# A change to a kernel

A Trainium2 kernel in Tile. Each change is traced through the code before it is run; then its result is given, and at the end why.

## The inputs

From the reference program:

~~~python
D_MODEL = 1024
BATCH = 1
SEQ = 512
DEPTH = 2
N_BRANCH = 4
MIX_W = D_MODEL // N_BRANCH
HEAD_DIM = 64
CONV_A_K = 31
NA_HEADS = MIX_W // HEAD_DIM
NA_ROWS = 8
NA_COLS = 16
GRID_W = 64
DIL_HEADS = MIX_W // HEAD_DIM
DIL_PAIRS = ((128, 1), (512, 4), (2048, 16))
SWA_Q_HEADS = MIX_W // HEAD_DIM
SWA_KV_HEADS = SWA_Q_HEADS // 2
SWA_WINDOW = 128
Q_BLOCK = 128
ROPE_THETA = 500000.0
ROPE_DIMS = HEAD_DIM // 4
D_FF = 2816
FFN_CONV_K = 3
EPS = 1e-6
NEG_INF = -1e30
IN_SIZES = (
    N_BRANCH * D_MODEL,
    2 * MIX_W,
    3 * NA_HEADS * HEAD_DIM,
    3 * DIL_HEADS * HEAD_DIM,
    SWA_Q_HEADS * HEAD_DIM,
    2 * SWA_KV_HEADS * HEAD_DIM,
)
N_IN = sum(IN_SIZES)
IN_SPLITS = [int(s) for s in np.cumsum(IN_SIZES)[:-1]]
kernel_name = 'hybrid_gated_parallel_encoder'
_drawn_inputs = setup_inputs
def setup_inputs(seed: int = 0) -> dict:
    key = jax.random.key(seed)
    ks = jax.random.split(key, 24)
    f32 = jnp.float32
    def nrm(k, shape, scale):
        return jax.random.normal(k, shape, f32) * scale
    def gain(k, shape):
        return 1.0 + 0.02 * jax.random.normal(k, shape, f32)
    return {
        'x': nrm(ks[0], (BATCH, SEQ, D_MODEL), 1.0),
        'g_mix': gain(ks[1], (DEPTH, D_MODEL)),
        'w_in': nrm(ks[2], (DEPTH, D_MODEL, N_IN), D_MODEL ** -0.5),
        'gate_b': nrm(ks[3], (DEPTH, N_BRANCH, D_MODEL), 0.01),
        'a_conv_w': nrm(ks[4], (DEPTH, CONV_A_K, MIX_W), CONV_A_K ** -0.5),
        'a_conv_b': nrm(ks[5], (DEPTH, MIX_W), 0.01),
        'a_ln_g': gain(ks[6], (DEPTH, MIX_W)),
        'a_ln_b': nrm(ks[7], (DEPTH, MIX_W), 0.01),
        'na_qn': gain(ks[8], (DEPTH, HEAD_DIM)),
        'na_kn': gain(ks[9], (DEPTH, HEAD_DIM)),
        'na_rpb': nrm(ks[10], (DEPTH, NA_HEADS, 2 * NA_ROWS - 1, 2 * NA_COLS - 1), 0.1),
        'dil_qn': gain(ks[11], (DEPTH, HEAD_DIM)),
        'dil_kn': gain(ks[12], (DEPTH, HEAD_DIM)),
        'swa_qn': gain(ks[13], (DEPTH, HEAD_DIM)),
        'swa_kn': gain(ks[14], (DEPTH, HEAD_DIM)),
        'swa_sink': nrm(ks[15], (DEPTH, SWA_Q_HEADS), 1.0),
        'w_branch': nrm(ks[16], (DEPTH, N_BRANCH, MIX_W, D_MODEL), MIX_W ** -0.5),
        'w_out': nrm(ks[17], (DEPTH, D_MODEL, D_MODEL), D_MODEL ** -0.5),
        'g_ffn': gain(ks[18], (DEPTH, D_MODEL)),
        'w_up': nrm(ks[19], (DEPTH, D_MODEL, 2 * D_FF), D_MODEL ** -0.5),
        'ffn_conv_w': nrm(ks[20], (DEPTH, FFN_CONV_K, 2 * D_FF), FFN_CONV_K ** -0.5),
        'ffn_conv_b': nrm(ks[21], (DEPTH, 2 * D_FF), 0.01),
        'w_down': nrm(ks[22], (DEPTH, D_FF, D_MODEL), D_FF ** -0.5),
    }
def setup_inputs(seed=0):
    import zlib
    import numpy as np
    out = dict(_drawn_inputs(seed))
    spreads = {}
    factors = {'g_mix': 4.214,
     'gate_b': 8.0,
     'a_conv_b': 5.786,
     'a_ln_g': 4.534,
     'a_ln_b': 8.0,
     'na_qn': 8.0,
     'na_kn': 8.0,
     'na_rpb': 5.194,
     'dil_qn': 8.0,
     'dil_kn': 8.0,
     'swa_qn': 8.0,
     'swa_kn': 8.0,
     'swa_sink': 8.0,
     'g_ffn': 2.801,
     'ffn_conv_b': 5.59}
    for name, (base, spread) in spreads.items():
        noise = np.random.default_rng([zlib.crc32(name.encode()), seed]).standard_normal(out[name].shape)
        drawn = base * np.exp(spread * noise) if base else spread * noise
        out[name] = __import__('jax').numpy.asarray(drawn.astype(out[name].dtype))
    for name, factor in factors.items():
        out[name] = (out[name] * factor).astype(out[name].dtype)
    return out
~~~

## The kernel

This version passes the check below. Parts that the changes do not touch are left out, as marked.

~~~python
from contextlib import ExitStack
from itertools import chain
import numpy as np
import concourse.bass as bass
from concourse import mybir
F32 = mybir.dt.float32
F32R = mybir.dt.float32r
I32 = mybir.dt.int32
AF = mybir.ActivationFunctionType
ALU = mybir.AluOpType
AX = mybir.AxisListType
PSUM = bass.MemoryType.PSUM
P = 128
L = 2
D = 1024
S = 512
KT = D // P
NB = S // P
# ... lines 19 to 22 left out
SEVEN = (2, 3, 4, 5, 6, 7)
def up_steps():
    whole = lambda g: [('whole', 2 * g + i, s) for i in range(2) for s in range(2)]
    slots = {}
    for i, g in enumerate(SEVEN):
        for n, at in (('A11', 0), ('S3', 4), ('A22', 6), ('S2', 8), ('A12', 9), ('S1', 10), ('S4', 12)):
            slots[7 * i + at] = ('seven', g, n)
    steps = [w for g in range(SEVEN[0]) for w in whole(g)]
    after = [w for g in range(SEVEN[-1] + 1, NP2) for w in whole(g)]
    own = [slots[t] for t in sorted(slots)]
    late = [('held',) + w[1:] for w in after[:2]]
    own = own[:-4] + late[:1] + own[-4:-1] + late[1:] + own[-1:]
    return steps[:-2] + own[:1] + steps[-2:] + own[1:] + [('free',) + w[1:] for w in after[:2]] + after[2:]
UP_STEPS = up_steps()
GATE_STEPS = [('ga', 'A11'), ('ga', 'A12'), ('gb', 'A11'), ('gb', 'A12'), ('ga', 'S3'), ('ga', 'A22'), ('gb', 'S3'),
              ('gb', 'A22'), ('ga', 'S2'), ('ga', 'S1'), ('gb', 'S2'), ('gb', 'S1'), ('ga', 'S4'), ('gb', 'S4')]
MIX = (0, 1, 4, 5, 2, 3, 6, 7)
EARLY = (15, 16, 17, 18, 19, 20)
EPS = 1e-6
BIG = 1e30
EB = 4
LAG = 3
FIRST = 4000
_PAR = {}
_npar = 0
for _n, _w in (('g_mix', 8), ('g_ffn', 8), ('gate_b', 32), ('a_conv_w', 62), ('a_conv_b', 2), ('ln_g', 2),
# ... lines 49 to 52 left out
C_ID, C_ONE, C_COS, C_SIN, C_DIL, C_SWA = 0, 128, 136, 200, 264, 1160
NCST = 1544
NRES = C_DIL
WARM = 18
PHASE = 24
PHASES = [tuple(range(j, min(j + 2, NP2))) for j in range(0, NP2, 2)]
ORDER = (1, 2, 3, 0)
COL_A, COL_NA, COL_DIL, COL_SWA = 4096, 4608, 5376, 6144
def weight_units():
# ... lines 62 to 69 left out
    for n in ORDER[:3]:
        for d in range(8):
            units.append(('in_d', n * D + d * P, 1024))
# ... lines 73 to 78 left out
    for g in range(NP2):
        if g in SEVEN:
# ... lines 81 to 89 left out
def pack_weights(w_in, w_branch, w_out, w_up, w_down):
    out = np.empty((L, WLEN), np.float32)
    for l in range(L):
        off = 0
        for kind, a, n in UNITS:
# ... lines 95 to 103 left out
            elif kind == 'quarter':
                g, r, c = a
                if g in ('ga', 'gb'):
                    src = w_in[l][:, ORDER[3] * D:(ORDER[3] + 1) * D].reshape(4, 2, P, 2, 2, 2, P)
# ... lines 108 to 175 left out
class Trunk:
# ... lines 177 to 180 left out
    def weights(self, upto, ahead=3000, parts=1, queue=None):
        nc = self.nc
        while self.w_emitted < min(upto, len(self.w_list)):
# ... lines 184 to 189 left out
            with self.tc.high_priority(offset=ahead):
                self.w_fast = (self.w_fast + 1) % 4 if n == 0 else 0
                if n == 0 and self.w_fast in (3, 0):
                    raw = self.fp.tile([P, 1024], F32, name="w_raw", tag="w_more", bufs=2)
                else:
                    raw = self.wpool.tile([P, 1024], F32, name="w_raw", tag="w_raw", bufs=2)
                hi = self.wpool.tile([P, 1024], F32R, name="w_hi", tag="w_hi", bufs=3)
                lo = self.wpool.tile([P, 1024], F32R, name="w_lo", tag="w_lo", bufs=3)
                src = pieces()
                n = sum(p.shape[1] for p in src)
                if len(src) == 1:
                    cut = [slice(i * n // parts, (i + 1) * n // parts) for i in range(parts)]
# ... lines 202 to 206 left out
                for i in range(parts):
                    s = slice(i * n // parts, (i + 1) * n // parts)
                    w = nc.scalar.activation(hi[:, s], raw[:, s], AF.Copy)
                    self.first_hi = self.first_hi or w
                    nc.vector.tensor_tensor(lo[:, s], raw[:, s], hi[:, s].bitcast(F32), ALU.subtract)
            self.w_ready.append((hi, lo))
# ... lines 213 to 217 left out
    def mm(self):
        return self.psum.tile([P, 512], F32, name="mm", tag="mm", bufs=4)
    def aux(self):
        return self.psum.tile([P, 512], F32, name="aux", tag="aux", bufs=4)
    def prod(self, ps, wh, wl, xh, xl, start, stop):
        mm = self.nc.tensor.matmul
        mm(ps, lhsT=wh, rhs=xh, start=start, stop=False)
        mm(ps, lhsT=wh, rhs=xl, start=False, stop=False)
        self.last_mm = mm(ps, lhsT=wl, rhs=xh, start=False, stop=stop)
# ... lines 227 to 233 left out
        return self.tc.high_priority(offset=FIRST)
    def block(self, ps):
        hi, lo = self.unit()
        for k in range(KT):
            s = slice(k * P, (k + 1) * P)
            self.prod(ps, hi[:, s], lo[:, s], self.Xh[k], self.Xl[k], k == 0, k == KT - 1)
            if k == KT // 2 - 1:
                self.tick()
    def rsqrt(self, pool, x, shape, y):
        self.newton(x, pool.tile(shape, I32, name="rs_i", tag="rs_i", bufs=2),
                    pool.tile(shape, F32, name="rs_q", tag="rs_q", bufs=2), y)
    def newton(self, x, ii, q, y):
        v = self.nc.vector
        v.tensor_single_scalar(ii, x.bitcast(I32), 1, ALU.logical_shift_right)
        v.tensor_scalar(y.bitcast(I32), ii, -1.0, float(0x5f3759df), ALU.mult, ALU.add)
        for _ in range(3):
            v.scalar_tensor_tensor(q, y, -0.5, y, ALU.mult, ALU.mult)
            v.tensor_tensor(q, q, x, ALU.mult)
            v.scalar_tensor_tensor(y, q, 1.5, y, ALU.add, ALU.mult)
    def par(self, name, i, rows=slice(None)):
        c = _PAR[name] + i
        return self.prm[rows, c:c + 1]
    def start_norm(self, g):
        self.gains = lambda d: self.par(g, d)
        self.sqacc = self.norm.tile([P, S + PHASE], F32, name="sqacc", tag="RB", bufs=1)[:, :S]
        self.Xh, self.Xl = [], []
    def norm_tile(self, d, xn, pool, lead=False):
        nc = self.nc
        g = self.gains(d)
        xh = self.xpool.tile([P, S], F32R, name=f"xh{d}", tag=f"xh{d}", bufs=1)
        xl = self.xpool.tile([P, S], F32R, name=f"xl{d}", tag=f"xl{d}", bufs=1)
        if lead:
            nc.vector.tensor_scalar(xh[:, :256], xn[:, :256], g, None, ALU.mult)
            nc.scalar.activation(xh[:, 256:], xn[:, 256:], AF.Copy, scale=g)
        else:
            nc.scalar.activation(xh, xn, AF.Copy, scale=g)
        nc.vector.scalar_tensor_tensor(xl, xn, g, xh.bitcast(F32), ALU.mult, ALU.subtract)
        self.Xh.append(xh)
        self.Xl.append(xl)
        if d == 0:
            with self.tc.issue_after(self.first_hi.ins):
                nc.scalar.activation(self.sqacc, xn, AF.Square)
        else:
            sq = pool.tile([P, S], F32, name="sq", tag=self.sq_tag, bufs=2)
            nc.scalar.activation(sq, xn, AF.Square)
            nc.vector.tensor_tensor(self.sqacc, self.sqacc, sq, ALU.add)
    def broadcast_norm(self):
        nc = self.nc
# ... lines 282 to 302 stand in the diff
        nc = self.nc
        sqacc = self.sqacc
        self.rstd = self.norm.tile([P, NB], F32, name="rstd", tag="rstd", bufs=2)
        rstd = self.rstd
        def work():
            for _ in range(delay):
                yield
            ps = self.mm()
            for b in range(NB):
                nc.tensor.matmul(ps[:, b:b + 1], lhsT=sqacc[:, b * P:(b + 1) * P],
                                 rhs=self.cst[:, C_ONE:C_ONE + 1], start=True, stop=True)
            with self.first():
                v = self.norm.tile([P, NB], F32, name="ms", tag="ms", bufs=2)
                nc.vector.tensor_scalar(v, ps[:, 0:NB], 1.0 / D, EPS, ALU.mult, ALU.add)
                self.rsqrt(self.norm, v, [P, NB], rstd)
            row = self.dram.tile([S], F32, name="row", tag="row", bufs=2)
            nc.gpsimd.dma_start(row.rearrange("(p b) -> p b", p=P), rstd)
            for _ in range(mid):
                yield
            raw = self.scratch()
            nc.gpsimd.dma_start(raw, row.unsqueeze(0).broadcast_to([P, S]))
            for _ in range(later):
                yield
            self.RB = self.norm.tile([P, S + PHASE], F32, name="RB", tag="RB", bufs=1)[:, :S]
            nc.scalar.activation(self.RB.rearrange("q (b p) -> q b p", b=NB),
                                 raw.rearrange("q (p b) -> q b p", b=NB), AF.Copy)
            yield
        self.side.append(work())
    def glu(self):
        nc = self.nc
        for j in range(2):
# ... lines 334 to 336 left out
            ps = self.mm()
            self.block(ps)
            t = self.gp.tile([P, S], F32, name="t1", tag="t1", bufs=2)
            nc.vector.tensor_tensor(t, ps, self.RB, ALU.mult)
            th = self.gp.tile([P, S], F32, name="th", tag="th", bufs=3)
            nc.scalar.activation(th, t, AF.Tanh, scale=0.5)
            self.tick()
            ps = self.mm()
            self.block(ps)
            a = self.gp.tile([P, S], F32, name="t1", tag="t1", bufs=2)
            nc.vector.scalar_tensor_tensor(a, ps, 0.5, self.RB, ALU.mult, ALU.mult)
# ... lines 348 to 350 left out
    def conv(self):
# ... lines 352 to 354 left out
        for j in range(2):
            u = self.glu_u[j]
            acc = self.gp.tile([P, 542], F32, name="cv", tag="cv", bufs=4)[:, :S]
            w = lambda t: self.par('a_conv_w', j * 31 + t)
            v.tensor_scalar(acc, u[:, 0:S], w(0), self.par('a_conv_b', j), ALU.mult, ALU.add)
            for t in range(1, 31):
                self.after_mm(v.scalar_tensor_tensor(acc, u[:, t:t + S], w(t), acc, ALU.mult, ALU.add))
                if t % 5 != 2:
                    yield
            accs.append(acc)
        while not self.closing:
            yield
        mv = self.norm.tile([P, NB, 2], F32, name="mv", tag="mv", bufs=1)
        st = self.norm.tile([P, NB, 6], F32, name="bst", tag="bst", bufs=1)
        pss = []
        for h in range(2):
            ps = self.mm()
            for b in range(2):
                for j in range(2):
                    tb = 2 * h + b
                    nc.tensor.transpose(out=ps[:, (b * 2 + j) * P:(b * 2 + j + 1) * P],
                                        in_=accs[j][:, tb * P:(tb + 1) * P], identity=self.ident)
# ... lines 377 to 379 left out
            pss.append(ps)
        ve = self.norm.tile([P, NB], F32, name="ms", tag="ms", bufs=2)
        v.tensor_scalar(ve, mv[:, :, 1], 1.0, EPS, ALU.mult, ALU.add)
        r = self.norm.tile([P, NB], F32, name="rln", tag="rln", bufs=1)
        self.rsqrt(self.norm, ve, [P, NB], r)
        yield
# ... lines 386 to 413 left out
    def token_major(self, evac, banks=None):
        pss = [(banks or self.mm)() for _ in range(NB)]
        mm = self.nc.tensor.matmul
# ... lines 417 to 421 left out
        for k in range(KT - 2):
            if k % 2 == 0:
                hi, lo = self.unit()
# ... lines 425 to 427 left out
        hi, lo = self.unit()
# ... lines 429 to 437 left out
    def qk_stats(self, Q, nq, nk, rope):
# ... lines 439 to 441 left out
        ss = self.ap.tile([P, NB, 16], F32, name="ss", tag="ss", bufs=2)[:, :, :8]
# ... lines 443 to 468 left out
    def qk_norm(self, Q, nq, nk, gcol):
# ... lines 470 to 473 left out
        halves = (slice(0, 64), slice(64, 128))
# ... lines 475 to 487 left out
        steps = [[] for _ in range(4)]
# ... lines 489 to 539 left out
    def project_v(self, Vn, Vd):
        vn = self.ap.tile([P, 2, 2, 4, P], F32R, name="pt", tag="pt", bufs=2)
        turn = self.dram.tile([S // 8, 8, 4 * P], F32, name="turn", tag="turn", bufs=1)
# ... lines 543 to 580 left out
    def beside(self, g):
        done = []
        def work():
            yield from g
            done.append(True)
# ... lines 586 to 590 left out
    def attention(self, kind, V, yi):
# ... lines 592 to 654 left out
        def values(h, hf):
# ... lines 656 to 658 left out
            kbs = sorted(((kb, slice(P * (not e[0]), P * (1 + e[1]))) for kb, e in enumerate(ends)),
                         key=lambda x: x[1].start - x[1].stop)
            po = self.aux()
            for n, (kb, qs) in enumerate(kbs):
# ... lines 663 to 674 left out
            with self.first():
                nc.scalar.activation(tmp, po[64:128, :256], AF.Copy)
                v.tensor_tensor(rows, two(po[0:64, :256]), two(tmp), ALU.add)
                v.tensor_tensor(rows, two(po[0:64, 256:]), rows, ALU.add)
            if h % 2 == 1 and hf == 1:
# ... lines 680 to 684 left out
                nc.scalar.activation(oh, s_, AF.Copy)
                v.tensor_tensor(ol, s_, oh.bitcast(F32), ALU.subtract)
        items = [(h, i) for h in range(4) for i in pairs[0] + pairs[1]]
        es, n = {}, len(items)
        for t in range(n + LAG + 2):
# ... lines 690 to 698 left out
            yield 'free' if t == n - 2 else None
    def gates(self, n, blocks=range(8)):
# ... lines 701 to 705 left out
        for d in blocks:
            ps = self.mm()
            self.block(ps)
            t1 = self.gp.tile([P, S], F32, name="t1", tag="t1", bufs=2)
            v.tensor_tensor(t1, ps, self.RB, ALU.mult)
            th = self.gp.tile([P, S], F32, name="th", tag="th", bufs=3)
            nc.scalar.activation(th, t1, AF.Tanh, scale=0.5, bias=self.gbh[:, n * 8 + d:n * 8 + d + 1])
# ... lines 713 to 721 left out
    def gate_forms(self):
# ... lines 723 to 725 left out
        def work():
            xs = []
            def load(j):
                x = self.op.tile([P, 1024], F32, name="xf", tag=f"mh{j}", bufs=1)
                for e in range(2):
                    self.paced(nc.gpsimd.dma_start(x[:, e * S:(e + 1) * S], self.xres[2 * j + e]))
                xs.append(x)
            load(0)
            yield
            for j in range(4):
                x = xs[j]
                if j < 3:
                    load(j + 1)
                for e in range(2):
                    s = slice(e * S, (e + 1) * S)
                    nc.scalar.activation(x[:, s], x[:, s], AF.Copy, scale=self.par('g_mix', 2 * j + e))
                yield
                b11, b12, b21, b22 = (x[:, n * 256:(n + 1) * 256] for n in range(4))
                t = self.op.tile([P, 1024], F32, name="forms", tag=f"ml{j % 2}", bufs=1)
                t1, t2, t3, t4 = (t[:, n * 256:(n + 1) * 256] for n in range(4))
                v.tensor_tensor(t3, b12, b22, ALU.subtract)
# ... lines 747 to 753 stand in the diff
                yield
        self.side.append(work())
    def gate_x(self, n, j):
        form = {'S1': 0, 'S2': 1, 'S3': 2, 'A22': 3}.get(n)
        if form is not None:
            return [t[:, form * 256:(form + 1) * 256] for t in self.gforms[j]]
        k, h = {'A11': (0, 0), 'A12': (1, 0), 'S4': (1, 1)}[n]
        return [t[2 * j + k][:, h * 256:(h + 1) * 256] for t in (self.Xh, self.Xl)]
    def gate_unit(self, g, n):
        b = g, {'S3': 'B', 'A22': 'B', 'A12': 'C'}.get(n, 'A')
        start = n in ('S3', 'A11', 'A12')
        if start:
            self.banks[b] = self.mm() if n == 'A12' else self.aux()
        ps = self.banks[b]
        hi, lo = self.unit()
        for e in range(2):
            o = ps[:, e * 256:(e + 1) * 256]
            for j in range(4):
                s = slice((2 * j + e) * P, (2 * j + e + 1) * P)
                xh, xl = self.gate_x(n, j)
                for i, (w, x) in enumerate(((hi, xh), (hi, xl), (lo, xh))):
# ... lines 775 to 778 left out
    def gate_done(self, g, n, ps):
        nc = self.nc
        v = nc.vector
        if n in ('A11', 'S3', 'S2'):
            tag, bufs = ("th", 3) if n == 'S2' else ("t1", 2) if n == 'A11' else ("xn", 2)
            t = self.svs[g, n] = (self.op if n == 'S3' else self.gp).tile([P, S], F32, name="sv", tag=tag, bufs=bufs)
            with self.first():
                nc.scalar.activation(t, ps, AF.Copy)
        if n == 'S2':
            r, h = 1, 0
            v.tensor_tensor(t, self.banks[g, 'B'], t, ALU.subtract)
# ... lines 790 to 792 left out
        elif n == 'S1':
            r, h, t = 1, 1, self.svs[g, 'S3']
            with self.first():
                v.tensor_tensor(t, t, ps, ALU.subtract)
# ... lines 797 to 801 left out
        cols = slice(h * 256, (h + 1) * 256)
        half = self.RB[:, cols].unsqueeze(1).broadcast_to([P, 2, 256])
        v.tensor_tensor(two(t), two(ps if n == 'S4' else t), half, ALU.mult)
        for e in range(2):
# ... lines 806 to 812 left out
            nc.scalar.activation(self.ths[d][:, cols], t[:, e * 256:(e + 1) * 256], AF.Tanh, scale=0.5,
                                 bias=self.gbh[:, c:c + 1])
    def last_gate(self):
        self.banks, self.svs, self.ths = {}, {}, [None] * 8
        self.MH = [None] * 8
        for i, (g, n) in enumerate(GATE_STEPS):
            self.gate_unit(g, n)
            if i in (11, 13):
                bu = self.unit()
                for q, d in enumerate(MIX[:4] if i == 11 else MIX[4:]):
                    self.branch(ORDER[3], d, bu, self.ths[d], q)
    def branch(self, n, d, bu, th, q=None):
        nc = self.nc
        v = nc.vector
        while self.Y[n] is None:
            self.tick()
        yh, yl = self.Y[n]
        q = d % 4 if q is None else q
        ps = self.mm()
        for k in range(2):
            s = slice((q * 2 + k) * P, (q * 2 + k + 1) * P)
# ... lines 834 to 840 left out
        t = self.gp.tile([P, S], F32, name="t1", tag="t1", bufs=2)
        v.scalar_tensor_tensor(t, th, 1.0, ps, ALU.add, ALU.mult)
        (v if n == ORDER[3] or n == ORDER[2] and d >= 4 else nc.gpsimd).tensor_tensor(m, m, t, ALU.add)
        if n == ORDER[3]:
# ... lines 845 to 847 left out
            nc.scalar.activation(mh, m, AF.Copy, scale=0.5)
            v.scalar_tensor_tensor(ml, m, 0.5, mh.bitcast(F32), ALU.mult, ALU.subtract)
            self.MH[d] = mh, ml
    def tick(self):
        for g in list(self.side):
            with self.tc.issue_after(self.last_mm.ins):
                r = next(g, 'end')
            if r == 'end':
                self.side.remove(g)
            if r in ('end', 'free') and g is self.head:
                self.head = None
                self.activate()
        self.served += self.pace
        while self.slow and self.served >= 0:
            us = next(self.slow[0], None)
            if us is None:
# ... lines 864 to 866 left out
        return bool(self.side)
    def activate(self):
        if self.head is None and self.waiting:
            self.head = self.waiting.pop(0)
            self.side.append(self.head)
# ... lines 872 to 874 left out
    def finish(self, g):
        while g in self.side or g in self.waiting:
            self.tick()
    def load_res(self, d, pool, tag="xr"):
        xr = pool.tile([P, S], F32, name="xr", tag=tag, bufs=2 if tag == "xr" else 1)
        self.nc.sync.dma_start(xr, self.xres[d])
        return xr
    def update(self, d, ps, pool, xr=None):
        nc = self.nc
        xr = xr or self.load_res(d, pool)
        xn = pool.tile([P, S], F32, name="xn", tag="xn", bufs=2)
# ... lines 886 to 923 stand in the diff
            return [t[:, form * 256:(form + 1) * 256] for t in self.forms[j]]
        k, h = {'A11': (0, 0), 'A12': (1, 0), 'S4': (1, 1)}[n]
        return [t[2 * j + k][:, h * 256:(h + 1) * 256] for t in (self.Xh, self.Xl)]
    def seven(self, g, n):
        nc = self.nc
        v = nc.vector
# ... lines 930 to 932 left out
        if start:
            st[bank] = self.mm() if bank == 'C' else self.aux()
        ps = st[bank]
        hi, lo = self.unit()
        for e in range(2):
            o = ps[:, e * 256:(e + 1) * 256]
            for j in range(4):
                s = slice((2 * j + e) * P, (2 * j + e + 1) * P)
                xh, xl = self.seven_x(n, j)
                for i, (w, x) in enumerate(((hi, xh), (hi, xl), (lo, xh))):
# ... lines 943 to 948 left out
        half = lambda h: self.RB[:, h * 256:(h + 1) * 256].unsqueeze(1).broadcast_to([P, 2, 256])
        place = lambda r, h: self.U[1 - r][:, :, 1 + h * 256:257 + h * 256]
        tags = {'A11': 0, 'S3': 2, 'S2': 4}
        if n in tags:
            st[n] = self.fp.tile([P, S], F32, name="sv", tag=f"e{tags[n] + g % 2}", bufs=1)
            with self.first():
                nc.scalar.activation(st[n], ps, AF.Copy)
        if n == 'S2':
            t = st['S2']
            v.tensor_tensor(t, st['B'], t, ALU.subtract)
# ... lines 959 to 962 left out
            v.tensor_tensor(place(0, 0), two(t), half(0), ALU.mult)
        elif n == 'S1':
            t = st['S3']
            with self.first():
                v.tensor_tensor(t, t, ps, ALU.subtract)
            v.tensor_tensor(place(1, 1), two(t), half(1), ALU.mult)
# ... lines 969 to 974 stand in the diff
    def conv_part(self, i, s):
        nc = self.nc
        v = nc.vector
        c = i + s * NF
        u = self.U[s][:, i % 2]
        y = self.fp.tile([P, S], F32, name=f"cy{s}", tag=f"cy{s}", bufs=2)
        w = lambda t: self.par('ffn_conv_w', c * 3 + t)
        nc.scalar.activation(y, u[:, 1:513], AF.Identity, scale=w(1), bias=self.par('ffn_conv_b', c))
        v.scalar_tensor_tensor(y, u[:, 0:512], w(0), y, ALU.mult, ALU.add)
        v.scalar_tensor_tensor(y, u[:, 2:514], w(2), y, ALU.mult, ALU.add)
        if s == 0:
            si = self.fp.tile([P, S], F32, name="fth", tag="fth", bufs=2)
# ... lines 987 to 991 left out
        if i % 2 == 0:
            self.fpair = self.fp.tile([P, 1024], F32, name="f", tag=f"fp{i // 2}", bufs=1)
# ... lines 994 to 998 left out
    def ffn(self, l, last):
        nc = self.nc
        v = nc.vector
        self.U = []
        for i in range(2):
            u = self.conv_tile(f"U{i}")
            nc.gpsimd.memset(u[:, :, 0:1], 0.0)
# ... lines 1006 to 1012 stand in the diff
            if kind == 'seven':
                self.seven(a, b)
                continue
            if kind == 'free':
                ps = held.pop((a, b))
            else:
                ps = self.mm()
                self.block(ps)
                self.tick()
            if kind == 'held':
                held[a, b] = ps
            else:
                v.tensor_tensor(self.U[b][:, a % 2, 1:513], ps, self.RB, ALU.mult)
# ... lines 1026 to 1031 left out
    def turn_res(self, d):
        nc = self.nc
        xr = self.fp.tile([P, S], F32, name="xr", tag="xr", bufs=2)
        nc.sync.dma_start(xr, self.xres[d])
        xn = self.fp.tile([P, S], F32, name="xn", tag="xn", bufs=2)
        nc.vector.transpose(xn, xr)
        rows = self.resT.rearrange("(i a) c -> a i c", a=32)
        for q in range(4):
            nc.sync.dma_start(rows[:, :, d * P + 32 * q:d * P + 32 * q + 32],
                              xn[32 * q:32 * q + 32].rearrange("a (i b) -> a i b", b=32))
# ... lines 1042 to 1055 left out
    def seven_unit(self, l, g, n):
        nc = self.nc
        q = lambda r, c: self.quarters[l][g, r - 1, c - 1]
        if n[0] == 'A':
            if n == 'A11':
                pool, tag = (self.op, "chain") if g in ('ga', 'gb') else (self.fp, "w_more")
                raw = pool.tile([P, 1024], F32, name="chain", tag=tag, bufs=2)
            else:
                raw = self.wpool.tile([P, 1024], F32, name="w_raw", tag="w_raw", bufs=2)
            nc.sync.dma_start(raw, q(int(n[1]), int(n[2])))
            self.raws[g, n] = raw
        else:
            raw = self.raws[g, 'A22' if n == 'S1' else 'A11']
        hi = self.wpool.tile([P, 1024], F32R, name="w_hi", tag="w_hi", bufs=3)
        lo = self.wpool.tile([P, 1024], F32R, name="w_lo", tag="w_lo", bufs=3)
        nc.scalar.activation(hi, raw, AF.Copy)
        nc.vector.tensor_tensor(lo, raw, hi.bitcast(F32), ALU.subtract)
# ... lines 1073 to 1075 left out
        return hi, lo
    def weight_sums(self, l):
        add = lambda *a, **k: self.paced(self.nc.gpsimd.dma_start(*a, **k))
# ... lines 1079 to 1087 left out
        b11, b12, b21, b22 = range(4)
        for d, s in ((s3, b12), (s1, b11)):
            for part, t, src in items:
                add(part(t, d), part(src, s))
                yield 9
        for d, s in ((s3, b11), (s1, b21)):
            for part, t, src in items:
                add(part(t, d), part(src, s), accum_op=ALU.add)
                yield 9
        for d, b, s in ((s2, s3, b21), (s4, s2, b22)):
            for part, t, src in items:
                add(part(t, d), part(t, b))
                yield 9
            for part, t, src in items:
                add(part(t, d), part(src, s), accum_op=ALU.add)
                yield 9
    def pair_tags(self, j):
        x = [f"x{n}{d}" for d in range(KT) for n in 'hl']
        late = [(f"lt{n // 2}", n % 2) for n in range(10)]
        hi = [f"fh{2 * j}", f"fh{2 * j + 1}"] if j < len(EARLY) else x[2 * (j - len(EARLY)):][:2]
        lo = ["lo", "lo"] if j == 0 else [(f"fp{j - 1}", 0), (f"fp{j - 1}", 1)]
        a = (["e0", "e1"], ["e2", "e3"], ["e4", "e5"], late[0:2], late[2:4], late[4:6],
             ["xr", "xr"], ["xn", "xn"], ["cy0", "cy0"], ["cy1", "cy1"], x[10:12])[j]
        s4 = (late[6:8], late[8:10], ["e6", "e7"], x[12:14], x[14:16], ["t3", "t2"])[j // 2]
        return hi + lo + a + s4
    def conv_tile(self, tag):
        shape = [P, 2, 514 + 56 * (tag == 'U1')] if tag[0] == 'U' else [P, S]
        return self.fp.tile(shape, F32, name=tag, tag=tag, bufs=1 if tag[0] == 'U' else 2)
    def split_pair(self, F, j, got):
        nc = self.nc
        v = nc.vector
        fi, fk = F[2 * j:2 * j + 2]
        def tile(t):
# ... lines 1121 to 1129 stand in the diff
        if j % 2 == 0:
            got['b'] = [tile(t) for t in tags[6:]]
        lo, hi = slice(0, 256), slice(256, 512)
        bh, bl = (t[:, (lo, hi)[j % 2]] for t in got['b'])
        a = self.fp.tile([P, S], F32, name="sum", tag="xr" if j < len(EARLY) else "fth", bufs=2)
        def split(h, l, x):
            nc.scalar.activation(h, x, AF.Copy)
            v.tensor_tensor(l, x, h.bitcast(F32), ALU.subtract)
        v.tensor_tensor(a[:, lo], fi[:, hi], fk[:, hi], ALU.subtract)
        v.tensor_tensor(fi[:, hi], fi[:, lo], fi[:, hi], ALU.subtract)
        v.tensor_tensor(a[:, hi], a[:, lo], fi[:, lo], ALU.subtract)
# ... lines 1141 to 1143 left out
        v.tensor_tensor(fk[:, lo], fk[:, lo], a[:, hi], ALU.add)
        split(bh, bl, fk[:, lo])
# ... lines 1146 to 1148 left out
    def down(self, F, last):
        nc = self.nc
        v = nc.vector
        mm = nc.tensor.matmul
        def prod(ps, x, w, c, start, stop, again=False):
            cols = slice(c * S, (c + 1) * S)
            mm(ps, lhsT=x[0], rhs=w[0][:, cols], start=start, stop=False, skip_group_check=again)
            mm(ps, lhsT=x[0], rhs=w[1][:, cols], start=False, stop=False, skip_group_check=again)
            self.last_mm = mm(ps, lhsT=x[1], rhs=w[0][:, cols], start=False, stop=stop, skip_group_check=again)
        got, todo = self.got, list(range(len(EARLY), NP2))
        A, B = ([self.mm() for _ in range(2)] for _ in range(2))
        E, C = ([self.aux() for _ in range(2)] for _ in range(2))
# ... lines 1161 to 1169 left out
        xt = {(b, 0): us[b // 2][:, b % 2, :S] for b in range(NB)}
        xt.update({(b, 1): self.conv_tile(f"cy{b % 2}") for b in range(NB)})
        if last:
            for b, h in ((2, 0), (3, 0), (0, 0), (1, 0), (2, 1), (3, 1), (0, 1), (1, 1)):
                nc.sync.dma_start(xt[b, h], self.resT[b * P:(b + 1) * P, h * S:(h + 1) * S])
            u = [self.fp.tile([P, S], F32, name="xn", tag="xn", bufs=2) for _ in range(2)]
        else:
            u = [xt[2, 1], xt[3, 1]]
            xr = [self.load_res(d, self.fp, f"e{d}" if d < 6 else "xr") for d in range(KT)]
        def add(t, x):
            v.tensor_tensor(t, t, x, ALU.add)
        for b in range(2):
            nc.scalar.activation(u[b], A[b], AF.Copy)
        for b in range(2):
            add(u[b], B[b])
        def less(t, x):
            v.tensor_tensor(t, t, x, ALU.subtract)
        for b in range(2):
# ... lines 1188 to 1191 left out
            else:
                v.tensor_tensor(t, u[b], C[b], ALU.add)
                v.tensor_tensor(t, E[b], t, ALU.subtract)
# ... lines 1195 to 1200 left out
        for banks, x, n, h in ((A, 'a12', 0, 1), (E, 'a22', 0, 0), (C, 's4', 2, 1)):
            whole = len(PHASES) - 2 * (banks is C)
            for js in PHASES[:whole]:
                w = self.unit()
                for e, j in enumerate(js):
                    for b in range(2):
                        prod(banks[b], got[j][x][b], w, e, False, j == NP2 - 1, True)
                if banks is C and not last and js[0] < 4:
                    for d in js:
                        self.update(d, self.turn_back(xt, d), self.fp, xr[d])
            ws = [(js, self.unit()) for js in PHASES[whole:]]
            for b in range(2):
                for js, w in ws:
                    for e, j in enumerate(js):
                        prod(banks[b], got[j][x][b], w, e, False, j == NP2 - 1, True)
                t = xt[n + b, h]
                if last or banks is C:
                    with self.first():
                        add(t, banks[b])
                elif banks is E:
                    v.tensor_tensor(t, banks[b], u[b], ALU.subtract)
                else:
                    nc.scalar.activation(t, banks[b], AF.Copy)
                if last:
                    self.store(xt, n + b, h)
        def rest():
            for d in range(4, KT):
                self.update(d, self.turn_back(xt, d), self.fp, xr[d])
                if d % 2 == 1:
                    yield
        if not last:
            self.side.append(rest())
    def turn_back(self, xt, d):
        ps = self.mm()
        for b in range(NB):
            self.nc.tensor.transpose(out=ps[:, b * P:(b + 1) * P],
                                     in_=xt[b, d // 4][:, d % 4 * P:(d % 4 + 1) * P], identity=self.ident)
# ... lines 1238 to 1240 left out
    def run(self):
        nc, tc = self.nc, self.tc
        with ExitStack() as st:
            pool = lambda name, **k: st.enter_context(tc.tile_pool(name=name, bufs=1, **k))
            self.const = pool("const")
            self.xpool = pool("xparts")
            self.wpool = pool("weights")
            self.norm = pool("norm")
            self.psum = pool("psum", space=PSUM)
# ... lines 1250 to 1256 stand in the diff
                    src = self.W[l, off:off + n * P].rearrange("(p c) -> p c", p=P)
                    off += n * P
                    if kind == 'quad':
                        quads.append(src)
                    elif kind == 'quarter':
                        quarters[a] = src
# ... lines 1263 to 1266 left out
                    else:
                        if kind == 'out' and a == 0:
                            for i, (g, s) in enumerate(GATE_STEPS):
# ... lines 1270 to 1273 left out
                for kind, a, b in UP_STEPS:
                    if kind == 'seven':
                        self.w_list.append((kind, (l, a, b)))
                    elif kind != 'free':
# ... lines 1278 to 1286 left out
            self.side, self.slow, self.waiting, self.head = [], [], [], None
            self.pace = self.served = 0.0
            self.cst = self.const.tile([P, NRES], F32, name="cst", tag="cst", bufs=1)
            self.ident = self.cst[:, C_ID:C_ID + P]
            self.prm = self.const.tile([P, NPAR], F32, name="prm", tag="prm", bufs=1)
            warm = self.const.tile([P, 1], F32, name="warm", tag="warm", bufs=1)
            with tc.tile_pool(name="first", bufs=1, reuse_waits="tile") as first:
# ... lines 1294 to 1296 left out
                ps = self.aux()
# ... lines 1298 to 1303 left out
                for d in range(KT):
                    if d == 0:
                        xn = x0[:, KT:]
                        for s in (slice(0, KT + 256), slice(KT + 256, KT + S)):
                            nc.sync.dma_start(x0[:, s], self.X0[:, s])
                    else:
                        xn = first.tile([P, S], F32, name="xn", tag="xn", bufs=7)
                        nc.sync.dma_start(xn, self.xT[d - 1])
# ... lines 1312 to 1314 left out
                    self.norm_tile(d, xn, first, d == 0)
                    if d in (1, 3):
                        self.weights(2 + d // 2, 0)
                    if d == 2:
                        nc.sync.dma_start(self.prm, self.PAR[0])
                nc.sync.dma_start(self.cst, self.CST[:, :NRES])
                self.finish_norm(7, 10)
# ... lines 1322 to 1327 stand in the diff
    def layer(self, l):
        tc = self.tc
        last = l == L - 1
        self.Y, self.mixed, self.MH, self.glu_u = [None] * 4, [], [], []
        with tc.tile_pool(name="gate", bufs=1, reuse_waits="tile") as self.gp:
            with tc.tile_pool(name="attn", bufs=1, reuse_waits="tile") as self.ap:
                self.scratch = lambda: self.gp.tile([P, S], F32, name="raw", tag="t1", bufs=2)
                pss = self.token_major(None, self.aux) if l == 0 else self.early
                Q = self.new_Q()
                for b in range(NB):
                    self.evac_q(Q)(b, pss[b])
# ... lines 1339 to 1355 left out
                self.side.append(self.conv())
                V = self.new_V()
                Q = self.project_swa(V)
                ready = self.beside(self.qk_stats(Q, 4, 2, 2))
                swa = chain(ready, self.qk_norm(Q, 4, 2, 4), self.attention('swa', V, 3))
                self.queue(swa)
                self.pace = 3.6
                for n in ORDER[:2]:
# ... lines 1364 to 1369 stand in the diff
                self.gates(ORDER[2], range(4, 8))
                self.finish(forms)
                self.closing = True
                self.last_gate()
# ... lines 1374 to 1382 stand in the diff
                                ws.append(self.unit())
                            hi, lo = ws[e]
                            for i in range(k0, k1):
                                k = MIX[i]
                                s = slice(k * P, (k + 1) * P)
# ... lines 1388 to 1394 stand in the diff
            self.resT = self.dram.tile([S, D], F32, name="resT", tag="resT", bufs=1)
        with tc.tile_pool(name="ffn", bufs=1, reuse_waits="tile") as self.fp:
            self.scratch = lambda: self.fp.tile([P, S], F32, name="raw", tag="cy0", bufs=2)
# ... lines 1398 to 1403 stand in the diff
            self.sq_tag = "fth"
            self.start_norm('g_mix')
# ... lines 1406 to 1411 stand in the diff
        nc = self.nc
        gb = self.const.tile([P, 32], F32, name="gbh", tag="gbh", bufs=2)
        o = _PAR['gate_b']
        nc.vector.tensor_scalar(gb, self.prm[:, o:o + 32], 0.5, None, ALU.mult)
        self.gbh = gb
        o = _PAR['qkg']
# ... lines 1418 to 1424 left out
        for t in range(4):
            g = self.prm[:, o + 16 * t:o + 16 * t + 16].unsqueeze(1).broadcast_to([P, NB, 16])
            for c0, lst, nm in ((C_COS, self.rope_c, 'rc'), (C_SIN, self.rope_s, 'rs')):
                r = self.const.tile([P, NB, 16], F32, name=f"{nm}{t}", tag=f"{nm}{t}", bufs=1)
                nc.vector.tensor_tensor(r, self.cst[:, c0:c0 + 64].rearrange("p (b e) -> p b e", b=NB), g, ALU.mult)
                lst.append(r)
def kernel(**inputs):
# ... lines 1432 to 1445 left out
    out = nc.dram_tensor("out", (S, D), F32, kind="ExternalOutput").ap()
# ... lines 1447 to 1449 left out
    return np.asarray(r.results[0]["out"]).reshape(1, S, D)
~~~

## The check

Each version is built for the chip and then run in the instruction-level simulator with its race detector on. The run must end, and the outputs must be finite and agree with the reference within bounds. A version can fail by a data race, a semaphore race, a deadlock, NaN or inf, wrong values, a read of memory that it has not written, or a refusal by the build. The simulator fills memory that was never written with NaN and refuses most reads of bytes that still belong to an earlier tile. Tile gives a tile its slot at its first write; tiles of one tag take their slots in the order in which the code first writes them, while other ready work may be reordered; a deadlock over slots is found when the kernel is built.

## Change 1, to the kernel above

~~~diff
--- before.py
+++ after.py
@@ -282,21 +282,29 @@
         v = nc.vector
         sqacc = self.sqacc
         def work():
-            tile = lambda n, t, dt: self.fp.tile([P, S], dt, name=n, tag=t, bufs=1)
-            one, hi, lo = (tile(n, t, F32R) for n, t in (("one", "e0"), ("sqh", "e1"), ("sql", "e2")))
-            v.memset(one[:, :P].bitcast(F32), 1.0)
+            yield
+            one, dg = (self.fp.tile([P, S], F32, name=n, tag=t, bufs=1) for n, t in (("one", "e0"), ("dg", "e1")))
+            v.memset(one[:, :P], 1.0)
+            ps = self.aux()
+            for b in range(NB):
+                nc.tensor.matmul(ps[:, b:b + 1], lhsT=sqacc[:, b * P:(b + 1) * P],
+                                 rhs=self.cst[:, C_ONE:C_ONE + 1], start=True, stop=True)
             with self.first():
-                nc.scalar.activation(hi, sqacc, AF.Copy)
-                v.tensor_tensor(lo, sqacc, hi.bitcast(F32), ALU.subtract)
+                ms = self.norm.tile([P, NB], F32, name="ms", tag="ms", bufs=2)
+                v.tensor_scalar(ms, ps[:, 0:NB], 1.0 / D, EPS, ALU.mult, ALU.add)
+                r = self.norm.tile([P, NB], F32, name="rstd", tag="rstd", bufs=2)
+                self.rsqrt(self.norm, ms, [P, NB], r)
+                for b in range(NB):
+                    nc.scalar.activation(dg[:, b * P:(b + 1) * P], self.ident, AF.Copy, scale=r[:, b:b + 1])
+            yield
             yield
             ps = self.aux()
-            for x in (hi, lo):
-                nc.tensor.matmul(ps, lhsT=one[:, :P], rhs=x, start=x is hi, stop=x is lo)
-            ms, q = (tile(n, t, F32) for n, t in (("ms", "e3"), ("rs_q", "e5")))
+            for b in range(NB):
+                nc.tensor.matmul(ps[:, b * P:(b + 1) * P], lhsT=one[:, :P], rhs=dg[:, b * P:(b + 1) * P], start=True,
+                                 stop=True)
             self.RB = self.norm.tile([P, S + PHASE], F32, name="RB", tag="RB", bufs=1)[:, :S]
             with self.first():
-                v.tensor_scalar(ms, ps, 1.0 / D, EPS, ALU.mult, ALU.add)
-                self.newton(ms, tile("rs_i", "e4", I32), q, self.RB)
+                nc.scalar.activation(self.RB, ps, AF.Copy)
             yield
         self.side.append(work())
     def finish_norm(self, delay, later=0, mid=0):
@@ -747,7 +755,7 @@
                 v.tensor_tensor(t1, b11, b12, ALU.subtract)
                 v.tensor_tensor(t2, t3, b11, ALU.subtract)
                 v.tensor_tensor(t4, b21, t2, ALU.add)
-                hi, lo = (self.op.tile([P, 1024], F32R, name="form", tag=f"gf{2 * j + n}", bufs=1) for n in range(2))
+                hi, lo = (self.formp.tile([P, 1024], F32R, name="form", tag=f"gf{2 * j + n}", bufs=1) for n in range(2))
                 nc.scalar.activation(hi, t, AF.Copy)
                 v.tensor_tensor(lo, t, hi.bitcast(F32), ALU.subtract)
                 self.gforms.append((hi, lo))
@@ -886,38 +894,26 @@
         nc.vector.tensor_tensor(xn, ps, xr, ALU.add)
         nc.sync.dma_start(self.xnew[d], xn)
         self.norm_tile(d, xn, pool)
+        return xn
     def new_res(self):
         return [self.dram.tile([P, S], F32, name=f"res{d}", tag=f"res{d}", bufs=2) for d in range(KT)]
-    def seven_forms(self):
+    def ffn_form(self, j, xs):
         nc = self.nc
         v = nc.vector
-        self.forms = []
-        tags = [f"lt{n}" for n in range(5)] + ["fp8", "fp9", "fp10"]
-        xs = []
-        for j in range(4):
-            x = self.fp.tile([P, 1024], F32, name="xf", tag=f"fp{2 + j}", bufs=1)
-            for e in range(2):
-                nc.gpsimd.dma_start(x[:, e * S:(e + 1) * S], self.xres[2 * j + e])
-            xs.append(x)
-        def work():
-            for j, x in enumerate(xs):
-                for e in range(2):
-                    s = slice(e * S, (e + 1) * S)
-                    nc.scalar.activation(x[:, s], x[:, s], AF.Copy, scale=self.par('g_ffn', 2 * j + e))
-                yield
-                b11, b12, b21, b22 = (x[:, n * 256:(n + 1) * 256] for n in range(4))
-                t = self.fp.tile([P, 1024], F32, name="forms", tag=f"fp{6 + j % 2}", bufs=1)
-                t1, t2, t3, t4 = (t[:, n * 256:(n + 1) * 256] for n in range(4))
-                v.tensor_tensor(t3, b12, b22, ALU.subtract)
-                v.tensor_tensor(t1, b11, b12, ALU.subtract)
-                v.tensor_tensor(t2, t3, b11, ALU.subtract)
-                v.tensor_tensor(t4, b21, t2, ALU.add)
-                hi, lo = (self.fp.tile([P, 1024], F32R, name="form", tag=tags[2 * j + n], bufs=1) for n in range(2))
-                nc.scalar.activation(hi, t, AF.Copy)
-                v.tensor_tensor(lo, t, hi.bitcast(F32), ALU.subtract)
-                self.forms.append((hi, lo))
-                yield
-        self.side.append(work())
+        x = self.op.tile([P, 1024], F32, name="xg", tag="xg", bufs=1)
+        for e in range(2):
+            nc.scalar.activation(x[:, e * S:(e + 1) * S], xs[e], AF.Copy, scale=self.par('g_ffn', 2 * j + e))
+        b11, b12, b21, b22 = (x[:, n * 256:(n + 1) * 256] for n in range(4))
+        t = self.op.tile([P, 1024], F32, name="forms", tag="forms", bufs=1)
+        t1, t2, t3, t4 = (t[:, n * 256:(n + 1) * 256] for n in range(4))
+        v.tensor_tensor(t3, b12, b22, ALU.subtract)
+        v.tensor_tensor(t1, b11, b12, ALU.subtract)
+        v.tensor_tensor(t2, t3, b11, ALU.subtract)
+        v.tensor_tensor(t4, b21, t2, ALU.add)
+        hi, lo = (self.formp.tile([P, 1024], F32R, name="form", tag=f"gf{2 * j + n}", bufs=1) for n in range(2))
+        nc.scalar.activation(hi, t, AF.Copy)
+        v.tensor_tensor(lo, t, hi.bitcast(F32), ALU.subtract)
+        self.forms.append((hi, lo))
     def seven_x(self, n, j):
         form = {'S1': 0, 'S2': 1, 'S3': 2, 'A22': 3}.get(n)
         if form is not None:
@@ -969,6 +965,8 @@
             for i in range(2):
                 self.conv_part(2 * g + i, 0)
         elif n == 'S4':
+            if g == SEVEN[-1]:
+                self.fp2 = self.right("late")
             v.tensor_tensor(place(0, 1), two(ps), half(1), ALU.mult)
             for i in range(2):
                 self.conv_part(2 * g + i, 1)
@@ -1006,7 +1004,6 @@
             nc.gpsimd.memset(u[:, :, 513:514], 0.0)
             self.U.append(u)
         self.F, self.got, self.silus, self.sevens, self.last = [], {}, {}, {}, last
-        self.seven_forms()
         held = {}
         self.pace = 0.0
         for kind, a, b in UP_STEPS:
@@ -1121,9 +1118,10 @@
             if isinstance(t, tuple):
                 t, n = t
                 if n == 0:
-                    self.halves[t] = self.fp.tile([P, 1024], F32R, name=f"p{t}", tag=t, bufs=1)
+                    pool = self.fp2 if t[:2] == "lt" else self.fp
+                    self.halves[t] = pool.tile([P, 1024], F32R, name=f"p{t}", tag=t, bufs=1)
                 return self.halves[t][:, n * S:(n + 1) * S]
-            pool = self.xpool if t[:2] in ("xh", "xl") else self.fp
+            pool = self.xpool if t[:2] in ("xh", "xl") else self.fp2 if t[:2] in ("fh", "t2", "t3") else self.fp
             return pool.tile([P, S], F32R, name=f"p{t}", tag=t, bufs=2 if t in ("lo", "xr", "xn", "cy0", "cy1") else 1)
         tags = self.pair_tags(j)
         ih, kh, il, kl, ah, al = (tile(t) for t in tags[:6])
@@ -1250,7 +1248,7 @@
             self.dram = pool("dram", space=bass.MemoryType.DRAM)
             self.w_list = []
             self.quads, self.sums, self.all_quads, self.quarters = [], [], [], []
-            self.halves, self.raws = {}, {}
+            self.halves, self.raws, self.side_pool = {}, {}, None
             for l in range(L):
                 off, quads, quarters, ups, mixing = 0, [], {}, {}, []
                 for kind, a, n in UNITS:
@@ -1322,6 +1320,13 @@
             self.xres = [self.X0[:, KT:]] + [self.xT[d] for d in range(KT - 1)]
             for l in range(L):
                 self.layer(l)
+    def right(self, name=None):
+        if self.side_pool:
+            self.side_pool.__exit__(None, None, None)
+            self.side_pool = None
+        if name:
+            self.side_pool = self.tc.tile_pool(name=name, bufs=1, side="right", reuse_waits="tile")
+            return self.side_pool.__enter__()
     def load_prm(self, l):
         self.prm = self.const.tile([P, NPAR], F32, name="prm", tag="prm", bufs=1)
         self.nc.sync.dma_start(self.prm, self.PAR[l])
@@ -1364,6 +1369,7 @@
                     self.gates(n)
                 self.gates(ORDER[2], range(4))
                 self.finish(swa)
+            self.formp = self.right("forms")
             with tc.tile_pool(name="outp", bufs=1, reuse_waits="tile") as self.op:
                 self.gate_forms()
                 forms = self.side[-1]
@@ -1374,9 +1380,10 @@
                 self.pace = 0.0
                 self.xnew = self.new_res()
                 self.start_norm('g_ffn')
+                self.forms = []
                 for d in range(0, KT, 2):
                     cuts = (0, KT - 2, KT) if d == 0 else (0, KT)
-                    pss, ws = [self.mm(), self.mm()], []
+                    pss, ws, new = [self.mm(), self.mm()], [], []
                     for k0, k1 in zip(cuts, cuts[1:]):
                         for e in range(2):
                             if k0 == 0:
@@ -1388,7 +1395,8 @@
                                 self.prod(pss[e], hi[:, s], lo[:, s], self.MH[k][0], self.MH[k][1], i == 0,
                                           i == KT - 1)
                             if k1 == KT:
-                                self.update(d + e, pss[e], self.op)
+                                new.append(self.update(d + e, pss[e], self.op))
+                    self.ffn_form(d // 2, new)
                 self.xres = self.xnew
                 self.broadcast_norm()
         if last:
@@ -1398,6 +1406,7 @@
             F = self.ffn(l, last)
             if last:
                 self.down(F, True)
+                self.right()
                 return
             self.load_prm(l + 1)
             self.xnew = self.new_res()
@@ -1406,6 +1415,7 @@
             self.down(F, False)
             self.finish_norm(5, 8, 4)
             self.early = self.token_major(None, self.aux)
+            self.right()
             self.xres = self.xnew
             self.sq_tag = "sq"
     def derive_params(self):
~~~

### Trace

1. The hunks, in order.
- `broadcast_norm`: `work()` now starts with a bare `yield`. It then uses `one`/`dg` (fp tags e0, e1), four column matmuls into an aux bank, `ms`/`rstd` in `norm`, and a diagonal `dg`. Two more yields follow, then four matmuls into a second aux bank, and a copy into `RB` (tag "RB", bufs=1).
- `gate_forms`: `hi, lo` come from `self.formp`, tags gf0..gf7.
- `update` returns `xn`; `ffn_form` replaces `seven_forms`, using op tags xg and forms, and formp tags gf0..gf7.
- `seven`: at S4 of the last g, `self.fp2 = self.right("late")`.
- `ffn`: the call of `seven_forms` is removed.
- `split_pair`: lt, fh, t2 and t3 tags come from `fp2`.
- `run`, `right`, `layer`: opening and closing of the right-hand pools, and the `new` list feeding `ffn_form`.

2. Arithmetic of the new norm. `ps[:, b:b + 1]` takes lhsT `sqacc[:, b*128:(b+1)*128]` and a column of ones, so partition p gets the sum of squares of token 128b+p. `ms` is [128, 4], and `r[:, b]` scales `self.ident` into block b of `dg`. The second product, ones.T @ dg block, gives r[n, b] in column 128b+n on every partition. That is the layout `RB` wants. All 512 columns of `dg` are written, and only `one[:, :P]` is read, which the memset fills. Four `start=True` matmuls in one bank clear bits but not data, as the Trainium skill's page on PSUM says, and each group is a single matmul, so no partial sum is lost. Operands and engines are legal here.

3. When does `self.RB` change? `tick` does `for g in list(self.side)` and one `next(g, 'end')` each. Before the change the first tick ran `work()` up to the `yield` ahead of `ps = self.aux()`, and the second ran on to the last `yield`, after `self.RB = ...`. Now:
- tick 1 stops at the bare `yield`;
- tick 2 does the column matmuls, rsqrt and `dg`, then stops;
- tick 3 goes from one `yield` to the next;
- tick 4 allocates and writes the new `RB`.

4. When is `self.RB` first read afterwards? `self.broadcast_norm()` ends the op pool's block and `ffn` follows. In `ffn`, the U tiles and memsets make no tick. `UP_STEPS` begins with `steps[:-2]`, whose first entry is ('whole', 0, 0), since SEVEN[0] is 2. That step runs `ps = self.mm()`, `self.block(ps)` and `self.tick()`. `block` ticks once, at `k == KT // 2 - 1`, k=3. Two ticks have then run when the line `v.tensor_tensor(self.U[b][:, a % 2, 1:513], ps, self.RB, ALU.mult)` is traced. The second step, ('whole', 0, 1), has four behind it and gets the new tile; a middle step and the last do as well.

5. Could something supply two extra ticks? `unit` is left out; even if it ticked once per call, step 0 would reach three, below four. No printed line between `broadcast_norm()` and step 0 ticks, and `update`, `prod` and `ffn_form` do not. Nothing sets `self.RB` in `start_norm`. So step 0 reads the Python object from the previous norm, the gate phase's `RB` tile.

6. What does that late read do to the slot? The old `RB`, `sqacc` (`tag="RB", bufs=1` in `start_norm`) and the new `RB` share one slot, in that order of first write. A tile's release depends on all its accessors, so the old `RB` cannot be released before the step-0 multiply. `sqacc` gets the slot at its first write, `nc.scalar.activation(self.sqacc, xn, AF.Square)` at d == 0, so that Square waits for the step-0 multiply.

7. Does the step-0 multiply need that Square in turn? It needs `ps`, which needs `self.Xh[k]` for k = 0..7. In `update`, `xn` is `tag="xn", bufs=2`. The d=0 `xn` is read by the Square, so its slot stays held until the Square has run. The d=2 `xn` needs that slot, and Xh[2] is made from it. Step 0's block needs Xh[2] at k=2. The circle is: Square(d=0) → old RB released → step-0 multiply → block → Xh[2] → xn(d=2) → slot of xn(d=0) → Square(d=0). Reordering ready work cannot open it, as each link is a slot or a data need. In the passing code the step-0 multiply read the new `RB`, made at tick 2, so old `RB` ended with the gates.

8. Remaining places. `gate_forms` and `ffn_form` share gf0..gf7 with bufs=1: the ffn tiles wait for the gate's last reads, all traced in `last_gate` earlier, so that closes. In `layer`, `new` holds two `xn` tiles, read by `ffn_form` before the next pair is written, within bufs=2. `right("late")` exits "forms" at S4 of g=7. S4 itself takes its moving operand from `self.Xh`, not `self.forms`, and `own[-1:]` is the last seven step, so no later step reads the forms.

9. `fp2` is first set at that S4. Whether some `split_pair` call comes before it lies in lines left out. The space sum of the two right-hand pools with the left-hand ones cannot be formed from the printed lines.

10. Weighing: the stale `self.RB` in the first FFN step of layer 0 is certain, and closes a cycle of slots through tags "RB" and "xn". It would be met while the kernel is built, before any value is computed, so a deadlock is the expected first failure. Were the release not to cover the late read, the same line would read bytes belonging to `sqacc` instead, a less likely form of the same fault.

Verdict before the run: it deadlocks (chance of passing: 5 in 100).

### Result

The version deadlocked.

~~~text
DeadlockException: Deadlock detected!
Tile prm_7158 (needed by I-7159, InstDMACopy from kernel.py::1332) is waiting for a slot of tag 'prm' (without tag= or offset=, a tile's tag is its name) of pool 'const' (bufs=1); all of that tag's slots are held by prm_73.
Tile sqacc_4381 (needed by I-4447, InstActivation from kernel.py::275) is waiting for a slot of tag 'RB' of pool 'norm' (bufs=1); all of that tag's slots are held by RB_663.
Tile sq_4561 (needed by I-4562, InstActivation from kernel.py::278) is waiting for a slot of tag 'sq' (without tag= or offset=, a tile's tag is its name) of pool 'outp' (bufs=2); all of that tag's slots are held by sq_4463, sq_4519.
Tile xr_4706 (needed by I-4707, InstDMACopy from kernel.py::888) is waiting for a slot of tag 'xr' (without tag= or offset=, a tile's tag is its name) of pool 'outp' (bufs=2); all of that tag's slots are held by xr_4608, xr_4650.
Tile xn_4610 (needed by I-4611, InstTensorTensor from kernel.py::894) is waiting for a slot of tag 'xn' (without tag= or offset=, a tile's tag is its name) of pool 'outp' (bufs=2); all of that tag's slots are held by xn_4440, xn_4554.
Tile mm_4783 (needed by I-4790, InstMatmult from kernel.py::224) is waiting for a slot of tag 'mm' (without tag= or offset=, a tile's tag is its name) of pool 'psum' (bufs=4); all of that tag's slots are held by mm_4576, mm_4577, mm_4674, mm_4675.
Tile w_hi_4896 (needed by I-4899, InstActivation from kernel.py::209) is waiting for a slot of tag 'w_hi' (without tag= or offset=, a tile's tag is its name) of pool 'weights' (bufs=3); all of that tag's slots are held by w_hi_4719, w_hi_4785, w_hi_4851.
Tile w_raw_4970 (needed by I-4973, InstDMACopy from kernel.py::205) is waiting for a slot of tag 'w_raw' (without tag= or offset=, a tile's tag is its name) of pool 'weights' (bufs=2); all of that tag's slots are held by w_raw_4895, w_raw_4933.
[cut]
~~~

## Trying a fix

Steps 3 to 7 found it: `RB` changes at tick four, step 0 multiplies after two. `sqacc_4381` waits on `RB_663`. The `xn` block comes later than step 7 says: `xn_4610` waits on `xn_4440` and `xn_4554`, `sq_4561` on two squares. `RB` must be rebound by tick two.

~~~diff
--- before.py
+++ after.py
@@ -283,5 +283,4 @@
         sqacc = self.sqacc
         def work():
-            yield
             one, dg = (self.fp.tile([P, S], F32, name=n, tag=t, bufs=1) for n, t in (("one", "e0"), ("dg", "e1")))
             v.memset(one[:, :P], 1.0)
@@ -297,5 +296,4 @@
                 for b in range(NB):
                     nc.scalar.activation(dg[:, b * P:(b + 1) * P], self.ident, AF.Copy, scale=r[:, b:b + 1])
-            yield
             yield
             ps = self.aux()
~~~

The tick inside the first block now makes `dg`, and the tick after that block makes the new `RB`, before the multiply is traced. The old `RB` then ends with the gates, so `sqacc` can take its slot. The diagonal norm, the direct forms and both right-hand pools stay. The remaining risk is a hidden one: the space of the `forms` and `late` pools, or a `split_pair` call before `fp2` exists. Both seem unlikely. Chance of passing: 83 in 100.

The patched version passed the check.

The pass confirms that rebinding `RB` by the second tick cures the fault; the patched version was not run on a chip. The two removed yields were not tested apart. "`RB` must be rebound by tick two" is too strong: `ffn` could instead tick until `work()` has rebound it, before the first multiply. The patch keeps the diagonal norm but gives up the tick of delay before the column matmuls and one of the two ticks that separated them from the diagonal ones.

## Why change 1 failed

The deciding rule comes from the code and the message: the single slot of tag "RB" stays with a tile until its last traced reader, so that reader may not depend on the tile that takes the slot next. Before the change the second tick, the `self.tick()` after step 0's `block`, ran `work()` past `self.RB = ...`. The multiply after that block therefore already named the new tile, and the old one ended with the gates.

On a chip. The build stops while the instructions are being ordered, so no program exists and nothing reaches a chip.

The trace in hindsight. Steps 4 to 6 decided it: two ticks at step 0 against four needed, and one "RB" slot shared with `sqacc`.

Step 7 has a false link: "The d=2 `xn` needs that slot", so the circle as it is drawn through Xh[2] does not close; that Xh[2] is made from the d=2 `xn` is true. Only the d=0 `xn` is held by the waiting Square; the other slot can be recycled until the `sq` tiles run out. By the spacing of the numbers in the message, the waiting `xn` is likely that of d=4, behind those of d=0 and d=3. The circle closes there, and also through the mm banks.

Step 5 rested partly on the left-out `unit`; the result agrees with it. Of step 10's two forms of the fault, the deadlock is the one that came, and the build stopped there. Step 9's doubt about `fp2` is settled by the patched version, which passes with those lines unchanged.

To carry over. When a generator run by ticks gains yields before it rebinds a shared attribute such as `self.RB`, count the ticks up to the attribute's first reader. If the reader gets the older tile of a bufs=1 tag, check whether that reader depends on the tag's next tile.
